# A change to a kernel

A Trainium2 kernel in raw Bass. Each change is traced through the code before it is run; then its result is given, and at the end why.

## The inputs

From the reference program:

~~~python
D_MODEL = 1024
BATCH = 1
SEQ = 256
DEPTH = 2
CTX_LEN = 256
GRID_W = 64
N_EVEN = (DEPTH + 1) // 2
N_ODD = DEPTH // 2
EPS = 1e-6
LRU_WIDTH = D_MODEL
LRU_BLOCKS = 16
LRU_BLOCK = LRU_WIDTH // LRU_BLOCKS
LRU_C = 8.0
CONV_WIDTH = 4
CONV_LEFT = 2
DN_HEADS = 8
DN_DK = 128
DN_DV = 128
DN_CHUNK = 64
DN_QKV = DN_HEADS * (2 * DN_DK + DN_DV)
GATE_COL_SCALE = 0.1
EVEN_SPLITS = [LRU_WIDTH, 2 * LRU_WIDTH, 2 * LRU_WIDTH + DN_QKV, 2 * LRU_WIDTH + DN_QKV + DN_HEADS * DN_DV,
               2 * LRU_WIDTH + DN_QKV + DN_HEADS * DN_DV + 2 * DN_HEADS]
EVEN_IN_COLS = 2 * LRU_WIDTH + DN_QKV + DN_HEADS * DN_DV + 4 * DN_HEADS
EVEN_MIX = LRU_WIDTH + DN_HEADS * DN_DV
N_Q_HEADS = 8
N_KV_HEADS = 4
Q_PER_KV = N_Q_HEADS // N_KV_HEADS
HEAD_DIM = 128
ROPE_AXIS_DIM = HEAD_DIM // 2
ROPE_THETA = 10000.0
Q_BLOCK = 128
ATT_COLS = (N_Q_HEADS + 2 * N_KV_HEADS) * HEAD_DIM
D_FF = 4 * D_MODEL
kernel_name = 'hybrid_rglru_gdn_gqa_prefix_dit'
F32 = jnp.float32
~~~

The reference program's inputs, by name, type and shape:

~~~text
x: float32 [1, 256, 1024]
c: float32 [1, 1024]
ctx: float32 [1, 256, 1024]
c_ctx: float32 [1024]
norm_mix_g: float32 [2, 1024]
norm_mlp_g: float32 [2, 1024]
w_mod: float32 [2, 1024, 6144]
b_mod: float32 [2, 6144]
mlp_w1: float32 [2, 1024, 4096]
mlp_w2: float32 [2, 4096, 1024]
even_w_in: float32 [1, 1024, 6176]
lru_conv_w: float32 [1, 4, 1024]
lru_conv_b: float32 [1, 1024]
lru_w_a: float32 [1, 2, 16, 64, 64]
lru_b_a: float32 [1, 2, 1024]
lru_w_i: float32 [1, 2, 16, 64, 64]
lru_b_i: float32 [1, 2, 1024]
lru_lambda: float32 [1, 2, 1024]
dn_conv_w: float32 [1, 4, 3072]
dn_a_log: float32 [1, 2, 8]
dn_dt_bias: float32 [1, 2, 8]
dn_norm_g: float32 [1, 128]
even_w_out: float32 [1, 2048, 1024]
attn_w_qkv: float32 [1, 1024, 2048]
attn_q_norm_g: float32 [1, 128]
attn_k_norm_g: float32 [1, 128]
attn_w_o: float32 [1, 1024, 1024]
final_norm_g: float32 [1024]
~~~

## The kernel

This version passes the check below. Parts that the changes do not touch are left out, as marked.

~~~python
from contextlib import ExitStack
import numpy as np
import concourse.bass as bass
from concourse import mybir
F32 = mybir.dt.float32
F32R = mybir.dt.float32r
ACT = mybir.ActivationFunctionType
ALU = mybir.AluOpType
ENG = mybir.EngineType
P = 128
D = 1024
KT = D // P
T = 512
CTX = 256
NT = T // P
# ... lines 16 to 22 left out
MOD_BATCH, MOD_ALL = 8, 48
PRIME_SPLIT, PRIME_EVAC, PRIME_SLOT, PRIME_MOD, PRIME_HID = 4, 4, 2, 4, 4
CONST_AT = {}
def make_consts():
# ... lines 27 to 36 left out
    half = P // 4
# ... lines 38 to 72 left out
        for half in (0, 1):
# ... lines 74 to 89 left out
def build(nc, a, out):
    ctx = ExitStack()
    with ctx:
# ... lines 93 to 114 left out
        beta = place("beta", [NT, 16])
        gate_raw = place("gate_raw", [NT, 32])
        g_log = place("g_log", [NT, 16])
        neg_eg = place("neg_eg", [NT, 16])
        e_rest = place("e_rest", [NT, 16])
# ... lines 120 to 132 left out
        qkv = F("qkv", 0, [24, T])
# ... lines 134 to 155 left out
        d_n = F("d_n", 80, [2, 4, P])
        d_t = F("d_t", 84, [2, 4, P])
        d_tt = F("d_tt", 88, [2, 4, P])
        d_at = F("d_at", 92, [2, 4, P])
        d_gu = F("d_gu", 96, [2, 4, P])
        d_vd = F("d_vd", 96, [2, 4, P])
        d_dt = F("d_dt", 100, [2, 4, P])
        d_vn = F("d_vn", 100, [2, 4, P])
        d_eg = F("d_eg", 104, [2, 4, P])
        d_qd = F("d_qd", 108, [2, 4, P])
        d_s = F("d_s", 112, [2, 4, P])
        d_r = F("d_r", 116, [2, 4, P])
        d_pc = F("d_pc", 120, [2, 4, P // 2])
# ... lines 169 to 171 left out
        k_tok = at("k_tok", mod_off + 8192, [2, 4, P])
        v_tok = at("v_tok", mod_off + 8192 + 4096, [2, 4, P])
# ... lines 174 to 191 left out
        bank = [ctx.enter_context(nc.psum_tensor(f"bank{i}", [P, 512], F32)) for i in range(8)]
        MODB, X0, X1, X2 = 4, 5, 6, 7
        def C(name):
            lo_, hi_ = CONST_AT[name]
            return cst[:, lo_:hi_]
# ... lines 197 to 238 left out
        l2 = {x: sem(f"l2_{x}") for x in ("sq", "ss", "rs", "out")}
# ... lines 240 to 243 left out
        p_tok, a_tok = sem("p_tok"), sem("a_tok")
        v_gu = sem("v_gu")
        p_dt, a_dt = sem("p_dt"), sem("a_dt")
        p_kk = sem("p_kk")
        v_n = sem("v_n")
        v_tt = sem("v_tt")
        p_x1, a_t1 = sem("p_x1"), sem("a_t1")
        v_at = sem("v_at")
        p_ks = sem("p_ks")
        v_r = sem("v_r")
        p_p, v_pc = sem("p_p"), sem("v_pc")
        p_tp, v_t = sem("p_tp"), sem("v_t")
        p_x, a_tt = sem("p_x"), sem("a_tt")
        p_vn, v_vn, v_vd = sem("p_vn"), sem("v_vn"), sem("v_vd")
        p_o, a_o, v_o = sem("p_o"), sem("a_o"), sem("v_o")
        p_s, v_s = sem("p_s"), sem("v_s")
        v_s0 = sem("v_s0")
# ... lines 261 to 263 left out
        p_pt, a_pt, p_pv, a_ah, v_al = sem("p_pt"), sem("a_pt"), sem("p_pv"), sem("a_ah"), sem("v_al")
        v_y, p_y, a_y, s_out = sem("v_y"), sem("p_y"), sem("a_y"), sem("s_out")
        norm_sems = {}
        for n in ("mix0", "mlp0", "mix1", "mlp1", "fin"):
            norm_sems[n] = {x: sem(f"{n}_{x}") for x in ("sq", "ss", "rt", "t", "hi", "lo")}
# ... lines 269 to 279 stand in the diff
                return v_.rearrange("p a (b two s) -> p (a b) two s", two=2, s=s_)[:, :, g]
            return v_.rearrange("p (b two s) -> p b two s", two=2, s=s_)[:, :, g]
        block = ctx.enter_context(nc.Block())
        w_dram = {"w_in": a["even_w_in"][0], "w_out": a["even_w_out"][0], "w_qkv": a["attn_w_qkv"][0], "w_o": a["attn_w_o"][0],
                  "w1_0": a["mlp_w1"][0], "w1_1": a["mlp_w1"][1], "w2_0": a["mlp_w2"][0], "w2_1": a["mlp_w2"][1]}
        @block.sync
        def _(sp):
            def rows(dst, r0, src, n):
                sp.dma_start(dst[r0:r0 + n, :], src).then_inc(s_in, 16)
# ... lines 289 to 323 left out
            for s in ORDER:
# ... lines 325 to 331 left out
                if s["name"] == "up00":
                    sp.wait_ge(mod_t, MOD_ALL // MOD_BATCH)
# ... lines 334 to 342 left out
                if s["name"] == "out":
# ... lines 344 to 347 left out
                    sp.wait_ge(mod_used, 2 * MOD_ALL + PRIME_MOD)
# ... lines 349 to 357 left out
        def _(pool):
# ... lines 359 to 361 left out
        def _(act):
# ... lines 363 to 368 left out
            def mod_copy(b):
                act.wait_ge(mod_used, 2 * MOD_BATCH * (b + 1) + PRIME_MOD)
                act.activation(mod_row[:, :], bank[MODB][:, :], ACT.Copy).then_inc(mod_rows, 1)
# ... lines 372 to 444 left out
            def norm(sems_, layer, which, c0, before=None):
                n = T - c0
                segs = [x for x in SEGS if x[1] >= c0]
                for k in range(KT):
                    if before:
                        act.wait_ge(evac_done, 2 * SEG[before]["pair"] + k + 1 + PRIME_EVAC)
                    act.activation(n_sq[:, k, 0:n], xT[:, k, c0:T], ACT.Square).then_inc(sems_["sq"], 1)
                act.preload_act_table_set("natural_log_exp_and_others")
                act.wait_ge(sems_["ss"], KT)
                alink(act.activation(n_rt[:, 0:n], bank[X0][:, 0:n], ACT.Ln, scale=1.0 / D, bias=C("eps")))
                act.activation(n_rs[:, 0:n], n_rt[:, 0:n], ACT.Exp, scale=-0.5).then_inc(sems_["rt"], 1)
# ... lines 456 to 461 left out
                for k in range(KT):
                    act.wait_ge(sems_["t"], k + 1)
                    for v, t0, t1 in segs:
                        sh = modv[:, layer, 3 * which, k, v:v + 1]
                        act.activation(h_hi[:, k, t0:t1], n_t[:, k % 4, t0 - c0:t1 - c0], ACT.Identity, bias=sh)\
                           .then_inc(sems_["hi"], 1)
# ... lines 468 to 470 left out
            for k in range(0, KT, 2):
                act.wait_ge(s_xps, k + 1)
                act.activation(xT[:, k], bank[X1][:, :], ACT.Copy).then_inc(s_xa, 1)
# ... lines 474 to 477 left out
            act.activation(wg_hi[:, :, :], wg[:, :, :], ACT.Copy).then_inc(s_gate, 1)
# ... lines 479 to 482 left out
            act.activation(gate_raw[:, :, :], gp, ACT.Copy).then_inc(s_gate, 1)
# ... lines 484 to 488 left out
            act.activation(gate_bias[:, 1, :], gate_bias[:, 1, :], ACT.Exp).then_inc(s_gate, 1)
# ... lines 490 to 492 left out
            act.activation(e_rest[:, :, :], bank[X1][:, 64:128].rearrange("p (n c) -> p n c", c=16), ACT.Exp).then_inc(s_gate, 1)
            for b in range(4):
# ... lines 495 to 506 left out
                for d in range(2):
                    for tt in range(2):
# ... lines 509 to 512 left out
                        act.activation(l_a[:, j], l_a[:, j], ACT.Exp, scale=cc).then_inc(l_exp, 1)
                act.wait_ge(l_w, b + 1)
                act.activation(l_t[:, :, :], l_t[:, :, :], ACT.Sqrt, scale=-1.0).then_inc(l_sqrt, 1)
            def rstd(sems_, tiles, scale):
                act.preload_act_table_set("natural_log_exp_and_others")
                for i in range(len(tiles) + 1):
                    if i < len(tiles):
                        if i >= 2:
                            act.wait_ge(sems_["ss"], i - 1)
                        x_, n = tiles[i]
                        act.activation(sq2[:, i % 2, 0:n], x_, ACT.Square).then_inc(sems_["sq"], 1)
                    if i >= 1:
                        j = i - 1
                        n = tiles[j][1]
                        act.wait_ge(sems_["ss"], j + 1)
                        if j >= 2:
                            act.wait_ge(sems_["out"], j - 1)
                        alink(act.activation(rt2[:, j % 2, 0:n], bank[(X0, X1)[j % 2]][:, 0:n], ACT.Ln, scale=scale, bias=C("eps")))
                        act.activation(rs2[:, j % 2, 0:n], rt2[:, j % 2, 0:n], ACT.Exp, scale=-0.5).then_inc(sems_["rs"], 1)
# ... lines 532 to 570 stand in the diff
            for t_ in range(16):
                if t_ == 8:
                    rstd(dnn, [(qkv[:, 16 + h], T) for h in range(8)], 1.0 / P)
                if t_ >= 8:
                    act.wait_ge(dnn["out"], t_ - 8 + 1)
                act.activation(mix_hi[:, t_], xc[:, t_] if t_ < 8 else qkv[:, 8 + t_], ACT.Copy).then_inc(s_mix_hi, 1)
            segment(SEG["out"])
            def mlp(layer, last):
                nm = f"mlp{layer}"
                norm(norm_sems[nm], layer, 1, 0 if layer == 0 else CTX, ("out", "wo")[layer])
                for half in (0, 1):
                    segment(SEG[f"up{layer}{half}"])
# ... lines 583 to 589 left out
            for h in range(4):
                act.wait_ge(p_v1, h + 1)
                act.activation(v1_tok[:, h].rearrange("p a c -> p (a c)"), bank[(X2, 3)[h % 2]][:, :], ACT.Copy).then_inc(a_v1, 1)
            def heads_out(h):
                act.wait_ge(p_pv, 2 * h + 2)
                act.activation(att_hi[:, h, CTX:T], bank[(X0, X1)[h % 2]][:, 0:T - CTX], ACT.Copy).then_inc(a_ah, 1)
            for i in range(17):
# ... lines 597 to 602 left out
                if i >= 1:
# ... lines 604 to 607 left out
                    act.activation(probT[:, j % 2].rearrange("p a c -> p (a c)"), bank[2 + j % 2][:, :], ACT.Copy).then_inc(a_pt, 1)
# ... lines 609 to 614 left out
            for i in range(4):
                act.wait_ge(p_y, i + 1)
                act.activation(o_tok[:, i // 2, (i % 2) * 512:(i % 2) * 512 + 512], bank[i][:, :], ACT.Copy).then_inc(a_y, 1)
        @block.vector
        def _(dve):
            dve.sem_inc(split_done, PRIME_SPLIT)
            dve.sem_inc(evac_done, PRIME_EVAC)
            dve.sem_inc(hid_done, PRIME_HID)
            def link(ins):
                dcount[0] += 1
                ins.then_inc(link_d, 1)
                dve.wait_ge(link_d, dcount[0])
            def split_lo(u, j):
                dve.wait_ge(hi_ready, u + 1)
                dve.tensor_tensor(w_lo[:, j % SPLIT], raw[:, j % RAW], w_hi[:, j % SPLIT].bitcast(F32),
                                  ALU.subtract).then_inc(split_done, 1)
# ... lines 631 to 634 left out
            def segment(s, last=False):
                per_body = 2 * s["upp"]
                name = s["name"]
                def evac(it, pair):
                    ps_done = it * per_body + (s["unit"] + (pair + 1) * s["upp"] + PRIME_SLOT)
                    if name in ("xr", "qkv"):
                        buf, cn, nt_, base_, cb = (xc, "conv_w", 8, 0, 0) if name == "xr" else (qkv, "dn_conv", 24, 8, 24)
                        cb = 2 * s["pair"]
                        for n, (j, o0, i0, w_) in enumerate(((1, 1, 0, 255), (0, 2, 0, 254), (3, 0, 1, 255))):
                            for t in range(2):
# ... lines 645 to 651 left out
                                ins = dve.scalar_tensor_tensor(
# ... lines 653 to 672 left out
                    else:
# ... lines 674 to 676 left out
                        for t in range(2):
                            tl = it * 4 + (2 * pair + t)
                            for v, t0, t1 in SEGS:
# ... lines 680 to 682 left out
                                ins = dve.scalar_tensor_tensor(
# ... lines 684 to 703 left out
            def evac_mod(b):
                dve.wait_ge(mod_t, b + 1)
                for half in range(2):
                    t_ = 16 * b + 8 * half
                    ps = bank[MODB][:, 256 * half:256 * half + 256].rearrange("p (i g w) -> p g i w", i=2, g=4)[:, :, :, 0:2]
                    b_ = V("b_mod", t_, 8).rearrange("p (g i) -> p g i", i=2).unsqueeze(3).to_broadcast([P, 4, 2, 2])
                    o_ = modv[:, :, :, :, :].rearrange("p l a k v -> p (l a k) v")[:, t_:t_ + 8]
                    link(dve.tensor_tensor(o_.rearrange("p (g i) v -> p g i v", i=2), ps, b_, ALU.add))
                dve.sem_inc(s_mod, 1)
# ... lines 713 to 716 left out
            def norm(sems_, layer, which, c0):
                n = T - c0
                segs = [x for x in SEGS if x[1] >= c0]
                dve.wait_ge(sems_["rt"], 1)
                if which is None:
                    return
                def scaled(k):
                    if k >= 4:
                        dve.wait_ge(sems_["lo"], k - 3)
                    for i, (v, t0, t1) in enumerate(segs):
                        ins = dve.scalar_tensor_tensor(out=n_t[:, k % 4, t0 - c0:t1 - c0], in0=xT[:, k, t0:t1],
                                                       scalar=gain[:, layer, which, k, v:v + 1],
                                                       in1=n_rs[:, t0 - c0:t1 - c0], op0=ALU.mult, op1=ALU.mult)
                    ins.then_inc(sems_["t"], 1)
                def low(k):
                    dve.wait_ge(sems_["hi"], len(segs) * (k + 1))
                    for v, t0, t1 in segs:
                        ins = dve.scalar_tensor_tensor(out=h_lo[:, k, t0:t1], in0=n_t[:, k % 4, t0 - c0:t1 - c0],
                                                       scalar=modv[:, layer, 3 * which, k, v:v + 1],
                                                       in1=h_hi[:, k, t0:t1].bitcast(F32), op0=ALU.add, op1=ALU.subtract)
                    ins.then_inc(sems_["lo"], 1)
# ... lines 738 to 746 left out
            dve.tensor_copy(vec[:, VEC_C:VEC_C + 96], bank[X0][:, 2 * P:2 * P + 96]).then_inc(s_vec, 1)
            for k in range(1, KT, 2):
                dve.wait_ge(s_xps, k + 1)
                dve.tensor_copy(xT[:, k], bank[X2][:, :]).then_inc(s_xd, 1)
# ... lines 751 to 757 left out
            dve.tensor_tensor(wg_lo[:, :, :], wg[:, :, :], wg_hi[:, :, :].bitcast(F32), ALU.subtract).then_inc(s_gate, 1)
# ... lines 759 to 770 left out
            link(dve.tensor_tensor(sp_a[:, :], sp_a[:, :], sp_b[:, :], ALU.mult))
            link(dve.tensor_tensor(sp_b[:, :], sp_a[:, :], sp_a[:, :], ALU.mult))
            link(dve.tensor_scalar(sp_p[:, :], sp_b[:, :], 1.0 / 17, None, ALU.mult))
            for n in range(15, 1, -2):
                link(dve.scalar_tensor_tensor(out=sp_p[:, :], in0=sp_p[:, :], scalar=1.0 / n, in1=sp_b[:, :], op0=ALU.add,
                                              op1=ALU.mult))
            link(dve.scalar_tensor_tensor(out=sp_p[:, :], in0=sp_p[:, :], scalar=1.0, in1=sp_a[:, :], op0=ALU.add, op1=ALU.mult))
            link(dve.tensor_scalar(sp_x[:, :], sp_x[:, :], 0.0, None, ALU.max))
            link(dve.scalar_tensor_tensor(out=sp_x[:, :], in0=sp_p[:, :], scalar=2.0, in1=sp_x[:, :], op0=ALU.mult, op1=ALU.add))
            link(dve.scalar_tensor_tensor(out=g_log[:, :, :], in0=sp_x[:, 0:64].rearrange("p (n c) -> p n c", c=16), scalar=-1.0,
                                          in1=gate_bias[:, 1, :].unsqueeze(1).to_broadcast([P, NT, 16]), op0=ALU.mult,
                                          op1=ALU.mult))
# ... lines 783 to 788 stand in the diff
                                         op1=ALU.mult).then_inc(l_w, 1)
                for d in range(2):
                    ins = dve.tensor_tensor(l_i[:, 2 * d:2 * d + 2], l_i[:, 2 * d:2 * d + 2], xc[:, 2 * b:2 * b + 2], ALU.mult)
                link(ins)
                dve.wait_ge(l_sqrt, b + 1)
                link(dve.tensor_tensor(l_i[:, :, :], l_i[:, :, :], l_t[:, :, :], ALU.mult))
                for tt in range(2):
                    dve.tensor_tensor_scan(l_q[:, tt], l_a[:, tt], l_i[:, tt], 0.0, ALU.mult, ALU.add)
                    j = 2 + tt
                    ins = dve.tensor_tensor_scan(l_q[:, j, CTX - 1::-1], l_a[:, j, CTX - 1::-1], l_i[:, j, CTX - 1::-1],
                                                 0.0, ALU.mult, ALU.add)
                link(ins)
                for tt in range(2):
                    j = 2 + tt
                    ins = dve.tensor_tensor_scan(l_q[:, j, T - 1:CTX - 1:-1], l_a[:, j, T - 1:CTX - 1:-1],
                                                 l_i[:, j, T - 1:CTX - 1:-1], l_q[:, j, 0:1], ALU.mult, ALU.add)
# ... lines 805 to 902 stand in the diff
            make_gain(1, 1)
            for t_ in range(8):
                dve.wait_ge(s_mix_hi, t_ + 1)
                dve.tensor_tensor(mix_lo[:, t_], xc[:, t_], mix_hi[:, t_].bitcast(F32), ALU.subtract).then_inc(s_mix_lo, 1)
            for h in range(8):
                dve.wait_ge(dnn["rs"], h + 1)
                y_ = qkv[:, 16 + h]
                link(dve.scalar_tensor_tensor(out=y_, in0=y_, scalar=V("dn_g"), in1=rs2[:, h % 2], op0=ALU.mult, op1=ALU.mult))
                dve.tensor_tensor(y_, y_, siluz[:, h], ALU.mult).then_inc(dnn["out"], 1)
            for h in range(8):
                dve.wait_ge(s_mix_hi, 9 + h)
                dve.tensor_tensor(mix_lo[:, 8 + h], qkv[:, 16 + h], mix_hi[:, 8 + h].bitcast(F32), ALU.subtract)\
# ... lines 915 to 925 left out
            for i in range(12):
                dve.wait_ge(qkn["rs"], i + 1)
                y_, n, gn = (q1[:, i], T - CTX, "q_g") if i < 8 else (k1[:, i - 8], T, "k_g")
# ... lines 929 to 931 left out
            for i in range(6):
                b_ = i % 2
                y_ = q1[:, 2 * i:2 * i + 2, :] if i < 4 else k1[:, 2 * i - 8:2 * i - 6, CTX:T]
# ... lines 935 to 938 left out
                dve.tensor_tensor(y_, rope_a[:, b_], rope_b[:, b_], ALU.add).then_inc(v_rope, 1)
            def head_low(h):
                dve.wait_ge(a_ah, h + 1)
                dve.tensor_tensor(att_lo[:, h, CTX:T], bank[(X0, X1)[h % 2]][:, 0:T - CTX], att_hi[:, h, CTX:T].bitcast(F32),
                                  ALU.subtract).then_inc(v_al, 1)
# ... lines 944 to 962 left out
        def _(pe):
            pe.sem_inc(slot_free, PRIME_SLOT)
            pe.sem_inc(mod_used, PRIME_MOD)
# ... lines 966 to 973 left out
            def mod_flip(b):
                pe.wait_ge(mod_rows, b + 1)
                for i in range(4):
                    mm = pe.transpose(bank[MODB][:, i * P:(i + 1) * P], mod_row[:, i * P:(i + 1) * P], C("ident"))
# ... lines 978 to 985 stand in the diff
                    mod_unit(m, m % RAW, c % 4, c // 4 * UNIT_C)
                    mod_next[0] += 1
            def segment(s, hi, lo, n0, ready=None):
                per_body = 2 * s["upp"]
# ... lines 990 to 1011 left out
            def sumsq(sems_, n):
                for k in range(KT):
                    pe.wait_ge(sems_["sq"], k + 1)
                    pe.matmul(bank[X0][:, 0:n], C("ones"), n_sq[:, k, 0:n], start=(k == 0), stop=(k == KT - 1))\
                      .then_inc(sems_["ss"], 1)
# ... lines 1017 to 1019 left out
            pe.transpose(bank[X0][:, 2 * P:2 * P + 96], rowsC[0:96, :], C("ident")[0:96, 0:96]).then_inc(s_rows, 1)
# ... lines 1021 to 1053 left out
            for t_ in range(8):
                if t_ >= 1:
                    pe.wait_ge(l_sig, 4 * t_)
                for d in range(2):
                    for g in range(2):
                        mm = pe.matmul(bank[2 * d + g][:, :], lru_w[:, 2 * d + g, t_], xc[:, t_], start=True, stop=True)
                mm.then_inc(s_lps, 1)
# ... lines 1061 to 1176 stand in the diff
            segment(SEG["out"], mix_hi, mix_lo, 0)
            def mlp(layer, last):
                nm, n0 = f"mlp{layer}", 0 if layer == 0 else CTX
                sumsq(norm_sems[nm], T - n0)
                for half in (0, 1):
                    s_ = SEG[f"up{layer}{half}"]
                    segment(s_, h_hi, h_lo, n0, normed(nm) if half == 0 else None)
                    segment(SEG[f"down{layer}{half}"], hid_hi, hid_lo, n0,
# ... lines 1185 to 1199 left out
            for i in range(6):
                if i >= 2:
                    pe.wait_ge(v_rope, i - 1)
                y_ = q1[:, 2 * i:2 * i + 2, :] if i < 4 else k1[:, 2 * i - 8:2 * i - 6, CTX:T]
                pe.matmul(bank[i % 2][:, :], C("rot"), y_, start=True, stop=True).then_inc(p_rot, 1)
            pe.wait_ge(v_rope, 6)
            pe.wait_ge(a_v1, 4)
            def scores(i):
                if i >= 2:
                    pe.wait_ge(a_ex, i - 1)
                h, qt = i // 2, i % 2
                pe.matmul(bank[i % 2][:, :], q1[:, h, qt * P:(qt + 1) * P], k1[:, h // 2], start=True, stop=True).then_inc(p_sc, 1)
# ... lines 1212 to 1261 left out
~~~

## The check

Each version is built for the chip and then run in the instruction-level simulator with its race detector on. The run must end, and the outputs must be finite and agree with the reference within bounds. A version can fail by a data race, a semaphore race, a deadlock, NaN or inf, wrong values, a read of memory that it has not written, or a refusal by the build. The simulator fills memory that was never written with NaN and refuses most reads of bytes that still belong to an earlier tile.

## Change 1, to the kernel above

~~~diff
--- before.py
+++ after.py
@@ -269,11 +269,17 @@
         dcount = [0]
         acount = [0]
         STEPS = [(hg, st, (st, (1, 0, 3, 2)[st])) for hg in range(2) for st in range(4)]
-        MOD_TURN = {2: 3, 5: 4}
+        HALVES = 2 * len(STEPS)
+        MOD_TURN = 8
         LEVELS = (2, 4, 8, 16, 32, 64)
         BA, BB, BC = (0, 2), (1, 3), (X0, X1)
-        def lev(ss, l, g):
-            return (ss * len(LEVELS) + l) * 2 + g + 1
+        def half(q):
+            hg, st, chunk = STEPS[q // 2]
+            return q % 2, 4 * hg, st, chunk[q % 2]
+        def lev(q, l):
+            return q * len(LEVELS) + l + 1
+        def out_count(q):
+            return 2 * (q // 4) + q % 2 + 1
         def half_cols(buf, g, a_, s_):
             v_ = buf[:, g, a_] if a_ is not None else buf[:, g]
             if a_ is None:
@@ -532,39 +538,50 @@
             act.wait_ge(l_out, 8)
             act.wait_ge(evac_done, 2 * SEG["out"]["pair"] + PRIME_EVAC)
             act.wait_ge(s_silu, 24)
+            mod_copy(2)
             rstd(l2, [(qkv[:, t_], T) for t_ in range(16)], 1.0)
-            mod_copy(2)
-            for ss, (hg, st, chunk) in enumerate(STEPS):
-                if ss in MOD_TURN:
-                    mod_copy(MOD_TURN[ss])
-                seg_ = st // 2
-                if st % 2 == 0:
-                    for i in range(4):
-                        n = i // 2
-                        act.wait_ge(p_tok, (ss // 2) * 4 + i + 1)
-                        dst = (k_tok, v_tok)[i % 2][:, n].rearrange("p a c -> p (a c)")
-                        act.activation(dst, bank[(X2, X0)[i % 2]][:, :], ACT.Copy).then_inc(a_tok, 1)
-                for g in range(2):
-                    q_ = 2 * ss + g
-                    act.wait_ge(p_dt, q_ + 1)
-                    if ss >= 1:
-                        act.wait_ge(v_s, q_ - 1)
-                    act.activation(d_dt[:, g].rearrange("p a c -> p (a c)"), bank[BA[g]][:, :], ACT.Exp)
-                    act.activation(d_eg[:, g].rearrange("p a c -> p (a c)"), bank[BB[g]][:, :], ACT.Exp).then_inc(a_dt, 1)
-                for g in range(2):
-                    q_ = 2 * ss + g
-                    act.wait_ge(p_x1, q_ + 1)
-                    act.activation(d_t[:, g].rearrange("p a c -> p (a c)"), bank[BB[g]][:, :], ACT.Copy).then_inc(a_t1, 1)
+            mod_copy(3)
+            def flat(ap):
+                return ap.rearrange("p a c -> p (a c)")
+            def tokens(i):
+                act.wait_ge(p_tok, i + 1)
+                act.activation(flat((v_tok, k_tok)[i % 4 // 2][:, i % 2]), bank[X2][:, :], ACT.Copy).then_inc(a_tok, 1)
+            def decays(q):
+                g = q % 2
+                act.wait_ge(p_dt, q + 1)
+                if q >= 2:
+                    act.wait_ge(v_s, q - 1)
+                act.activation(flat(d_dt[:, g]), bank[BA[g]][:, :], ACT.Exp)
+                act.activation(flat(d_eg[:, g]), bank[BB[g]][:, :], ACT.Exp).then_inc(a_dt, 1)
+            def pairs(q):
+                act.wait_ge(p_x1, q + 1)
+                act.activation(flat(d_t[:, q % 2]), bank[BB[q % 2]][:, :], ACT.Copy).then_inc(a_t1, 1)
+            tokens(0)
+            tokens(1)
+            decays(0)
+            pairs(0)
+            for q in range(HALVES + 1):
+                this, tail, prep = q < HALVES, q >= 1, q + 1 < HALVES
+                if q == MOD_TURN:
+                    mod_copy(4)
                 for l in range(len(LEVELS)):
-                    for g in range(2):
-                        act.wait_ge(p_x, lev(ss, l, g))
-                        act.activation(d_tt[:, g].rearrange("p a c -> p (a c)"), bank[BB[g]][:, :], ACT.Copy).then_inc(a_tt, 1)
-                if st % 2 == 0:
-                    for g in range(2):
-                        act.wait_ge(p_o, 2 * ss + g + 1)
-                        n = chunk[g]
-                        act.activation(qkv[:, 16 + 4 * hg:20 + 4 * hg, n * P:(n + 1) * P],
-                                       bank[BB[g]][:, :].rearrange("p (a c) -> p a c", a=4), ACT.Copy).then_inc(a_o, 1)
+                    if this and l in (2, 4) and q % 4 == 0:
+                        tokens(q + 1 + l // 2)
+                    if prep and l in (2, 4) and q % 4 == 3:
+                        tokens(q + l // 2)
+                    if this:
+                        act.wait_ge(p_x, lev(q, l))
+                        act.activation(flat(d_tt[:, q % 2]), bank[BB[q % 2]][:, :], ACT.Copy).then_inc(a_tt, 1)
+                    if l == 1 and tail:
+                        g, h0, st, n = half(q - 1)
+                        if st % 2 == 0:
+                            act.wait_ge(p_o, q)
+                            act.activation(qkv[:, 16 + h0:20 + h0, n * P:(n + 1) * P],
+                                           bank[BB[g]][:, :].rearrange("p (a c) -> p a c", a=4), ACT.Copy).then_inc(a_o, 1)
+                    if l == 2 and prep:
+                        decays(q + 1)
+                    if l == 4 and prep:
+                        pairs(q + 1)
             mod_copy(5)
             act.wait_ge(v_o, 8)
             act.wait_ge(v_s, 16)
@@ -783,6 +800,8 @@
             dve.tensor_scalar(lru_c, lru_c, -LRU_C, None, ALU.mult).then_inc(s_gate, 1)
             segment(SEG["yr"])
             for b in range(4):
+                if b == 3:
+                    evac_mod(1)
                 dve.wait_ge(l_exp, 4 * (b + 1))
                 link(dve.tensor_tensor(l_q[:, :, :], l_a[:, :, :], l_a[:, :, :], ALU.mult))
                 dve.scalar_tensor_tensor(out=l_t[:, :, :], in0=l_q[:, :, :], scalar=1.0, in1=l_t[:, :, :], op0=ALU.add,
@@ -805,98 +824,126 @@
                 link(ins)
                 link(dve.tensor_tensor(l_q[:, 0:2], l_q[:, 0:2], l_q[:, 2:4], ALU.add))
                 dve.tensor_tensor(xc[:, 2 * b:2 * b + 2], l_q[:, 0:2], gy[:, 2 * b:2 * b + 2], ALU.mult).then_inc(l_out, 2)
-                if b == 2:
-                    evac_mod(1)
             dve.wait_ge(s_gate, 7)
             link(dve.tensor_scalar(neg_eg[:, :, :], neg_eg[:, :, :], -1.0, None, ALU.mult))
+            evac_mod(2)
             for t_ in range(16):
                 dve.wait_ge(l2["rs"], t_ + 1)
                 dve.scalar_tensor_tensor(out=qkv[:, t_], in0=qkv[:, t_], scalar=float(P) ** -0.5 if t_ < 8 else 1.0,
                                          in1=rs2[:, t_ % 2], op0=ALU.mult, op1=ALU.mult).then_inc(l2["out"], 1)
-            evac_mod(2)
-            for ss, (hg, st, chunk) in enumerate(STEPS):
-                heads = slice(4 * hg, 4 * hg + 4)
-                def cols(buf, g):
-                    n = chunk[g]
-                    return buf[:, n, 8 * g + 4 * hg:8 * g + 4 * hg + 4].unsqueeze(2).to_broadcast([P, 4, P])
-                def mask(name, w_=P):
-                    return C(name).unsqueeze(1).to_broadcast([P, 4, w_])
-                def flat(ap):
-                    return ap.rearrange("p a c -> p (a c)")
-                def ps4(b_, c0_=0, w_=P):
-                    return bank[b_][:, c0_:c0_ + 4 * w_].rearrange("p (a c) -> p a c", a=4)
+            evac_mod(3)
+            def cols(buf, q):
+                g, h0, st, n = half(q)
+                return buf[:, n, 8 * g + h0:8 * g + h0 + 4].unsqueeze(2).to_broadcast([P, 4, P])
+            def mask(name, w_=P):
+                return C(name).unsqueeze(1).to_broadcast([P, 4, w_])
+            def ps4(b_, c0_=0, w_=P):
+                return bank[b_][:, c0_:c0_ + 4 * w_].rearrange("p (a c) -> p a c", a=4)
+            def log_gates(q):
+                g, h0, st, n = half(q)
                 if st == 0:
-                    if ss:
-                        dve.wait_ge(p_s, 2 * ss)
-                    link(dve.memset(d_s[:, :, :, :], 0.0))
-                    if ss == 0:
-                        dve.wait_ge(l2["out"], 16)
-                        dve.sem_inc(v_s0, 1)
-                for g in range(2):
-                    if ss:
-                        dve.wait_ge(p_s, 2 * ss - 1 + g)
-                    dve.tensor_tensor(d_gu[:, g], mask(("le", "ge")[g]), cols(g_log, g), ALU.mult).then_inc(v_gu, 1)
-                for g in range(2):
-                    q_ = 2 * ss + g
-                    dve.wait_ge(a_dt, q_ + 1)
-                    dve.wait_ge(p_kk, 2 * q_ + 1)
-                    for a_ in range(4):
-                        ins = dve.scalar_tensor_tensor(out=d_n[:, g, a_], in0=bank[BC[g]][:, a_ * P:(a_ + 1) * P],
-                                                       scalar=beta[:, chunk[g], 8 * g + 4 * hg + a_:8 * g + 4 * hg + a_ + 1],
-                                                       in1=d_dt[:, g, a_], op0=ALU.mult, op1=ALU.mult)
-                    ins.then_inc(v_n, 1)
-                    dve.wait_ge(v_n, q_ + 1)
-                    link(dve.tensor_tensor(d_r[:, g], d_n[:, g], mask(("pair_f", "pair_r")[g]), ALU.mult))
-                    dve.tensor_tensor(d_tt[:, g], mask("ident"), d_r[:, g], ALU.subtract).then_inc(v_tt, 1)
-                for g in range(2):
-                    q_ = 2 * ss + g
-                    n = chunk[g]
-                    dve.wait_ge(p_kk, 2 * q_ + 2)
-                    link(dve.tensor_tensor(d_at[:, g], ps4(BA[g]), d_dt[:, g], ALU.mult))
-                    dve.tensor_tensor(d_qd[:, g], qkv[:, heads, n * P:(n + 1) * P], d_eg[:, g], ALU.mult)
-                    dve.tensor_tensor(d_at[:, g], d_at[:, g], mask(("le", "ge")[g]), ALU.mult).then_inc(v_at, 1)
+                    link(dve.memset(d_s[:, g], 0.0))
+                if q >= 2:
+                    dve.wait_ge(p_s, q - 1)
+                dve.tensor_tensor(d_gu[:, g], mask(("le", "ge")[g]), cols(g_log, q), ALU.mult).then_inc(v_gu, 1)
+            def system(q):
+                g, h0, st, n = half(q)
+                dve.wait_ge(a_dt, q + 1)
+                dve.wait_ge(p_kk, 2 * q + 1)
+                for a_ in range(4):
+                    c_ = 8 * g + h0 + a_
+                    ins = dve.scalar_tensor_tensor(out=d_n[:, g, a_], in0=bank[BC[g]][:, a_ * P:(a_ + 1) * P],
+                                                   scalar=beta[:, n, c_:c_ + 1], in1=d_dt[:, g, a_], op0=ALU.mult, op1=ALU.mult)
+                ins.then_inc(v_n, 1)
+            def pairs(q):
+                g = q % 2
+                dve.wait_ge(v_n, q + 1)
+                link(dve.tensor_tensor(d_r[:, g], d_n[:, g], mask(("pair_f", "pair_r")[g]), ALU.mult))
+                dve.tensor_tensor(d_tt[:, g], mask("ident"), d_r[:, g], ALU.subtract).then_inc(v_tt, 1)
+            def scores(q):
+                dve.wait_ge(p_kk, 2 * q + 2)
+                link(dve.tensor_tensor(d_at[:, q % 2], ps4(BA[q % 2]), d_dt[:, q % 2], ALU.mult))
+            def decayed_q(q):
+                g, h0, st, n = half(q)
+                dve.tensor_tensor(d_qd[:, g], qkv[:, h0:h0 + 4, n * P:(n + 1) * P], d_eg[:, g], ALU.mult)
+            def masked_scores(q):
+                g = q % 2
+                dve.tensor_tensor(d_at[:, g], d_at[:, g], mask(("le", "ge")[g]), ALU.mult).then_inc(v_at, 1)
+            def rest_of_v(q):
+                g, h0, st, n = half(q)
+                dve.wait_ge(p_ks, q + 1)
+                dve.wait_ge(a_tok, q // 4 * 4 + 2)
+                for a_ in range(4):
+                    c_ = 8 * g + h0 + a_
+                    ins = dve.scalar_tensor_tensor(out=d_r[:, g, a_], in0=bank[BC[g]][:, a_ * P:(a_ + 1) * P],
+                                                   scalar=neg_eg[:, n, c_:c_ + 1], in1=v_tok[:, n % 2, a_],
+                                                   op0=ALU.mult, op1=ALU.add)
+                ins.then_inc(v_r, 1)
+            def values(q):
+                g = q % 2
+                dve.wait_ge(p_vn, q + 1)
+                dve.tensor_tensor(d_vn[:, g], ps4(BA[g]), cols(beta, q), ALU.mult).then_inc(v_vn, 1)
+                dve.wait_ge(v_vn, q + 1)
+                dve.tensor_tensor(d_vd[:, g], d_vn[:, g], cols(e_rest, q), ALU.mult).then_inc(v_vd, 1)
+            def add_output(q):
+                g, h0, st, n = half(q)
+                dve.wait_ge(p_o, q + 1)
+                dve.wait_ge(a_o, 2 * (q // 4) + 2)
+                y_ = qkv[:, 16 + h0:20 + h0, n * P:(n + 1) * P]
+                dve.tensor_tensor(y_, y_, ps4(BB[g]), ALU.add).then_inc(v_o, 1)
+            def state(q):
+                g = q % 2
+                dve.wait_ge(p_s, q + 1)
+                last_col = (P - 1, 0)[g]
+                for a_ in range(4):
+                    ins = dve.scalar_tensor_tensor(out=d_s[:, g, a_], in0=d_s[:, g, a_],
+                                                   scalar=d_eg[:, g, a_, last_col:last_col + 1],
+                                                   in1=bank[BC[g]][:, a_ * P:(a_ + 1) * P], op0=ALU.mult, op1=ALU.add)
+                ins.then_inc(v_s, 1)
+                dve.wait_ge(v_s, q + 1)
+            dve.wait_ge(l2["out"], 16)
+            dve.sem_inc(v_s0, 1)
+            log_gates(0)
+            system(0)
+            pairs(0)
+            scores(0)
+            decayed_q(0)
+            masked_scores(0)
+            for q in range(HALVES + 1):
+                this, tail, prep = q < HALVES, q >= 1, q + 1 < HALVES
+                g = q % 2
                 for l, s_ in enumerate(LEVELS):
-                    for g in range(2):
-                        dve.wait_ge(p_p, lev(ss, l, g))
+                    if this:
+                        dve.wait_ge(p_p, lev(q, l))
                         dve.tensor_tensor(d_pc[:, g], ps4(BA[g], 0, P // 2), mask(f"m{s_}_" + "fr"[g], P // 2), ALU.mult)\
                            .then_inc(v_pc, 1)
-                    if l == 0:
-                        for g in range(2):
-                            dve.wait_ge(p_ks, 2 * ss + g + 1)
-                            dve.wait_ge(a_tok, 4 * (ss // 2 + 1))
-                            for a_ in range(4):
-                                c_ = 8 * g + 4 * hg + a_
-                                ins = dve.scalar_tensor_tensor(out=d_r[:, g, a_], in0=bank[BC[g]][:, a_ * P:(a_ + 1) * P],
-                                                               scalar=neg_eg[:, chunk[g], c_:c_ + 1], in1=v_tok[:, chunk[g] % 2, a_],
-                                                               op0=ALU.mult, op1=ALU.add)
-                            ins.then_inc(v_r, 1)
-                    for g in range(2):
-                        dve.wait_ge(p_tp, lev(ss, l, g))
+                    if l == 0 and this:
+                        rest_of_v(q)
+                    if l == 2 and tail:
+                        state(q - 1)
+                    if l == 2 and prep:
+                        log_gates(q + 1)
+                    if l == 3 and prep:
+                        system(q + 1)
+                    if l == 4 and prep:
+                        scores(q + 1)
+                    if l == 5 and prep:
+                        masked_scores(q + 1)
+                    if this:
+                        dve.wait_ge(p_tp, lev(q, l))
                         y_ = half_cols(d_t, g, None, s_)
                         x_ = bank[BA[g]][:, 256:512].rearrange("p (b s) -> p b s", s=s_)
                         dve.tensor_tensor(y_, y_, x_, ALU.subtract).then_inc(v_t, 1)
-                if ss in MOD_TURN:
-                    evac_mod(MOD_TURN[ss])
-                for g in range(2):
-                    dve.wait_ge(p_vn, 2 * ss + g + 1)
-                    dve.tensor_tensor(d_vn[:, g], ps4(BA[g]), cols(beta, g), ALU.mult).then_inc(v_vn, 1)
-                    dve.wait_ge(v_vn, 2 * ss + g + 1)
-                    dve.tensor_tensor(d_vd[:, g], d_vn[:, g], cols(e_rest, g), ALU.mult).then_inc(v_vd, 1)
-                for g in range(2):
-                    dve.wait_ge(p_s, 2 * ss + g + 1)
-                    last_col = (P - 1, 0)[g]
-                    for a_ in range(4):
-                        ins = dve.scalar_tensor_tensor(out=d_s[:, g, a_], in0=d_s[:, g, a_],
-                                                       scalar=d_eg[:, g, a_, last_col:last_col + 1],
-                                                       in1=bank[BC[g]][:, a_ * P:(a_ + 1) * P], op0=ALU.mult, op1=ALU.add)
-                    ins.then_inc(v_s, 1)
-                    dve.wait_ge(v_s, 2 * ss + g + 1)
-                if st % 2 == 1:
-                    for g in range(2):
-                        n = chunk[g]
-                        y_ = qkv[:, 16 + 4 * hg:20 + 4 * hg, n * P:(n + 1) * P]
-                        dve.wait_ge(a_o, 2 * (ss // 2) + 2)
-                        dve.tensor_tensor(y_, y_, ps4(BB[g]), ALU.add).then_inc(v_o, 1)
+                    if l == 0 and tail:
+                        values(q - 1)
+                    if l == 1 and tail and half(q - 1)[2] % 2 == 1:
+                        add_output(q - 1)
+                    if l == 1 and q == MOD_TURN:
+                        evac_mod(4)
+                    if l == 3 and prep:
+                        pairs(q + 1)
+                    if l == 4 and prep:
+                        decayed_q(q + 1)
             evac_mod(5)
             make_gain(0, 1)
             make_gain(1, 0)
@@ -978,8 +1025,7 @@
                 mm.then_inc(mod_t, 1)
             mod_next = [0]
             def mod_filler(n):
-                for _ in range(n):
-                    m = mod_next[0]
+                for m in range(mod_next[0], min(mod_next[0] + n, 2 * MOD_ALL)):
                     b, c = m // (2 * MOD_BATCH), m // 2 % MOD_BATCH
                     if b and m % (2 * MOD_BATCH) == 0:
                         pe.wait_ge(s_mod, b)
@@ -1061,116 +1107,142 @@
                 if t_ == 4:
                     mod_flip(1)
                 mod_filler((0, 7, 3, 6, 0, 0, 0, 16)[t_])
-            def sums(sems_, widths):
+            def sums(sems_, widths, filler=0):
                 for i, n in enumerate(widths):
                     pe.wait_ge(sems_["sq"], i + 1)
                     if i >= 2:
                         pe.wait_ge(sems_["rs"], i - 1)
                     pe.matmul(bank[(X0, X1)[i % 2]][:, 0:n], C("ones"), sq2[:, i % 2, 0:n], start=True, stop=True)\
                       .then_inc(sems_["ss"], 1)
+                    mod_filler(filler)
             pe.wait_ge(s_gate, 7)
-            sums(l2, [T] * 16)
+            mod_flip(2)
+            sums(l2, [T] * 16, 1)
             pe.wait_ge(l2["rs"], 16)
-            mod_flip(2)
+            mod_flip(3)
             pe.wait_ge(v_s0, 1)
-            for ss, (hg, st, chunk) in enumerate(STEPS):
-                fill = (0,) * 5 if ss in MOD_TURN else (2, 2, 2, 1, 1)
-                def feat(tile0, a_, g):
-                    n = chunk[g]
-                    return qkv[:, tile0 + 4 * hg + a_, n * P:(n + 1) * P]
-                if st % 2 == 0:
-                    for i in range(4):
-                        n = st + i // 2
-                        if i >= 2:
-                            pe.wait_ge(a_tok, (ss // 2) * 4 + i - 1)
-                        elif ss:
-                            pe.wait_ge(v_s, 2 * ss)
-                            pe.wait_ge(v_o, 2 * (ss // 2))
-                        for a_ in range(4):
-                            mm = pe.transpose(bank[(X2, X0)[i % 2]][:, a_ * P:(a_ + 1) * P],
-                                              qkv[:, (8, 16)[i % 2] + 4 * hg + a_, n * P:(n + 1) * P], C("ident"))
-                        mm.then_inc(p_tok, 1)
-                for g in range(2):
-                    pe.wait_ge(v_gu, 2 * ss + g + 1)
-                    if ss:
-                        pe.wait_ge(a_o, 2 * ((ss + 1) // 2))
-                        if ss >= 2:
-                            pe.wait_ge(v_o, 2 * (ss // 2))
-                    gu = d_gu[:, g].rearrange("p a c -> p (a c)")
-                    pe.matmul(bank[BA[g]][:, :], C(("gt", "lt")[g]), gu, start=True, stop=True)
-                    pe.matmul(bank[BB[g]][:, :], C("ones"), gu, start=True, stop=True).then_inc(p_dt, 1)
-                if ss in MOD_TURN:
-                    mod_flip(MOD_TURN[ss])
-                mod_filler(fill[0])
-                for g in range(2):
-                    q_ = 2 * ss + g
-                    if st % 2 == 0:
-                        pe.wait_ge(a_tok, 4 * (ss // 2 + 1))
-                    if ss:
-                        pe.wait_ge(v_s, q_ - 1)
-                    for a_ in range(4):
-                        mm = pe.matmul(bank[BC[g]][:, a_ * P:(a_ + 1) * P], feat(8, a_, g), feat(8, a_, g), start=True, stop=True)
-                    mm.then_inc(p_kk, 1)
-                    pe.wait_ge(a_dt, q_ + 1)
-                    for a_ in range(4):
-                        mm = pe.matmul(bank[BA[g]][:, a_ * P:(a_ + 1) * P], feat(8, a_, g), feat(0, a_, g), start=True, stop=True)
-                    mm.then_inc(p_kk, 1)
-                mod_filler(fill[1])
-                for g in range(2):
-                    pe.wait_ge(v_tt, 2 * ss + g + 1)
-                    for a_ in range(4):
-                        mm = pe.transpose(bank[BB[g]][:, a_ * P:(a_ + 1) * P], d_tt[:, g, a_], C("ident"))
-                    mm.then_inc(p_x1, 1)
-                for g in range(2):
-                    for a_ in range(4):
-                        mm = pe.matmul(bank[BC[g]][:, a_ * P:(a_ + 1) * P], feat(8, a_, g), d_s[:, g, a_], start=True, stop=True)
-                    mm.then_inc(p_ks, 1)
-                mod_filler(fill[2])
-                def first_product(l, g):
-                    for a_ in range(4):
-                        mm = pe.matmul(bank[BA[g]][:, a_ * 64:a_ * 64 + 64], d_n[:, g, a_], half_cols(d_t, g, a_, LEVELS[l]),
-                                       start=True, stop=True)
-                    mm.then_inc(p_p, 1)
-                for g in range(2):
-                    pe.wait_ge(a_t1, 2 * ss + g + 1)
-                    pe.wait_ge(v_at, 2 * ss + g + 1)
-                    first_product(0, g)
+            def feat(tile0, a_, q):
+                g, h0, st, n = half(q)
+                return qkv[:, tile0 + h0 + a_, n * P:(n + 1) * P]
+            def four(b_, lhsT, rhs, c0_=0, w_=P):
+                for a_ in range(4):
+                    mm = pe.matmul(bank[b_][:, c0_ + a_ * w_:c0_ + (a_ + 1) * w_], lhsT(a_), rhs(a_), start=True, stop=True)
+                return mm
+            def tokens(i):
+                q = i // 4 * 4
+                g, h0, st, n = half(q)
+                n += i % 2
+                if i:
+                    pe.wait_ge(a_tok, i)
+                if i % 4 < 2 and q:
+                    pe.wait_ge(v_r, q)
+                for a_ in range(4):
+                    mm = pe.transpose(bank[X2][:, a_ * P:(a_ + 1) * P],
+                                      qkv[:, (16, 8)[i % 4 // 2] + h0 + a_, n * P:(n + 1) * P], C("ident"))
+                mm.then_inc(p_tok, 1)
+            def decays(q):
+                g = q % 2
+                pe.wait_ge(v_gu, q + 1)
+                if q >= 2:
+                    pe.wait_ge((a_o, v_o)[half(q - 2)[2] % 2], out_count(q - 2))
+                gu = d_gu[:, g].rearrange("p a c -> p (a c)")
+                pe.matmul(bank[BA[g]][:, :], C(("gt", "lt")[g]), gu, start=True, stop=True)
+                pe.matmul(bank[BB[g]][:, :], C("ones"), gu, start=True, stop=True).then_inc(p_dt, 1)
+            def k_k(q):
+                if q >= 2:
+                    pe.wait_ge(v_s, q - 1)
+                four(BC[q % 2], lambda a_: feat(8, a_, q), lambda a_: feat(8, a_, q)).then_inc(p_kk, 1)
+            def k_q(q):
+                pe.wait_ge(a_dt, q + 1)
+                four(BA[q % 2], lambda a_: feat(8, a_, q), lambda a_: feat(0, a_, q)).then_inc(p_kk, 1)
+            def pairs(q):
+                pe.wait_ge(v_tt, q + 1)
+                for a_ in range(4):
+                    mm = pe.transpose(bank[BB[q % 2]][:, a_ * P:(a_ + 1) * P], d_tt[:, q % 2, a_], C("ident"))
+                mm.then_inc(p_x1, 1)
+            def k_state(q):
+                four(BC[q % 2], lambda a_: feat(8, a_, q), lambda a_: d_s[:, q % 2, a_]).then_inc(p_ks, 1)
+            def first_product(q, l):
+                g = q % 2
+                if l == 0:
+                    pe.wait_ge(a_t1, q + 1)
+                    pe.wait_ge(v_at, q + 1)
+                four(BA[g], lambda a_: d_n[:, g, a_], lambda a_: half_cols(d_t, g, a_, LEVELS[l]), 0, 64).then_inc(p_p, 1)
+            def second_product(q, l):
+                g = q % 2
+                pe.wait_ge(v_pc, lev(q, l))
+                if l:
+                    pe.wait_ge(a_tt, lev(q, l - 1))
+                four(BA[g], lambda a_: d_tt[:, g, a_], lambda a_: d_pc[:, g, a_], 256, 64).then_inc(p_tp, 1)
+            def flip(q, l):
+                pe.wait_ge(v_t, lev(q, l))
+                if l + 1 < len(LEVELS):
+                    first_product(q, l + 1)
+                for a_ in range(4):
+                    mm = pe.transpose(bank[BB[q % 2]][:, a_ * P:(a_ + 1) * P], d_t[:, q % 2, a_], C("ident"))
+                mm.then_inc(p_x, 1)
+            def values(q):
+                g = q % 2
+                pe.wait_ge(a_tt, lev(q, len(LEVELS) - 1))
+                pe.wait_ge(v_r, q + 1)
+                four(BA[g], lambda a_: d_tt[:, g, a_], lambda a_: d_r[:, g, a_]).then_inc(p_vn, 1)
+            def outputs(q):
+                g = q % 2
+                pe.wait_ge(v_vn, q + 1)
+                for a_ in range(4):
+                    o_ = bank[BB[g]][:, a_ * P:(a_ + 1) * P]
+                    pe.matmul(o_, d_vn[:, g, a_], d_at[:, g, a_], start=True, stop=False)
+                    mm = pe.matmul(o_, d_s[:, g, a_], d_qd[:, g, a_], start=False, stop=True)
+                mm.then_inc(p_o, 1)
+            def state(q):
+                g, h0, st, n = half(q)
+                pe.wait_ge(v_vd, q + 1)
+                pe.wait_ge(a_tok, q // 4 * 4 + 4)
+                four(BC[g], lambda a_: k_tok[:, n % 2, a_], lambda a_: d_vd[:, g, a_]).then_inc(p_s, 1)
+            tokens(0)
+            tokens(1)
+            decays(0)
+            k_k(0)
+            k_q(0)
+            pairs(0)
+            k_state(0)
+            first_product(0, 0)
+            for q in range(HALVES + 1):
+                this, tail, prep = q < HALVES, q >= 1, q + 1 < HALVES
                 for l in range(len(LEVELS)):
-                    for g in range(2):
-                        pe.wait_ge(v_pc, lev(ss, l, g))
-                        if l:
-                            pe.wait_ge(a_tt, lev(ss, l - 1, g))
-                        for a_ in range(4):
-                            mm = pe.matmul(bank[BA[g]][:, 256 + a_ * 64:256 + a_ * 64 + 64], d_tt[:, g, a_], d_pc[:, g, a_],
-                                           start=True, stop=True)
-                        mm.then_inc(p_tp, 1)
-                    for g in range(2):
-                        pe.wait_ge(v_t, lev(ss, l, g))
-                        if l + 1 < len(LEVELS):
-                            first_product(l + 1, g)
-                        for a_ in range(4):
-                            mm = pe.transpose(bank[BB[g]][:, a_ * P:(a_ + 1) * P], d_t[:, g, a_], C("ident"))
-                        mm.then_inc(p_x, 1)
-                for g in range(2):
-                    pe.wait_ge(a_tt, lev(ss, len(LEVELS) - 1, g))
-                    pe.wait_ge(v_r, 2 * ss + g + 1)
-                    for a_ in range(4):
-                        mm = pe.matmul(bank[BA[g]][:, a_ * P:(a_ + 1) * P], d_tt[:, g, a_], d_r[:, g, a_], start=True, stop=True)
-                    mm.then_inc(p_vn, 1)
-                mod_filler(fill[3])
-                for g in range(2):
-                    pe.wait_ge(v_vn, 2 * ss + g + 1)
-                    for a_ in range(4):
-                        o_ = bank[BB[g]][:, a_ * P:(a_ + 1) * P]
-                        pe.matmul(o_, d_vn[:, g, a_], d_at[:, g, a_], start=True, stop=False)
-                        mm = pe.matmul(o_, d_s[:, g, a_], d_qd[:, g, a_], start=False, stop=True)
-                    mm.then_inc(p_o, 1)
-                    pe.wait_ge(v_vd, 2 * ss + g + 1)
-                    for a_ in range(4):
-                        mm = pe.matmul(bank[BC[g]][:, a_ * P:(a_ + 1) * P], k_tok[:, chunk[g] % 2, a_], d_vd[:, g, a_],
-                                       start=True, stop=True)
-                    mm.then_inc(p_s, 1)
-                mod_filler(fill[4])
+                    if this:
+                        second_product(q, l)
+                    if l == 0 and tail:
+                        values(q - 1)
+                    if l == 1 and tail:
+                        outputs(q - 1)
+                    if l in (2, 4) and this:
+                        if q % 4 == 0:
+                            tokens(q + 1 + l // 2)
+                        elif q % 4 == 3 and prep:
+                            tokens(q + l // 2)
+                        else:
+                            mod_filler(1)
+                    if l == 3 and prep:
+                        k_k(q + 1)
+                    if l == 5 and prep:
+                        k_state(q + 1)
+                    if this:
+                        flip(q, l)
+                    if l == 0 and q == MOD_TURN:
+                        mod_flip(4)
+                    elif l == 0 and this:
+                        mod_filler(1)
+                    if l == 1 and tail:
+                        state(q - 1)
+                    if l == 2 and prep:
+                        decays(q + 1)
+                    if l == 3 and prep:
+                        k_q(q + 1)
+                    if l == 4 and prep:
+                        pairs(q + 1)
+                    if l == 5 and prep:
+                        first_product(q + 1, 0)
             mod_flip(5)
             sums(dnn, [T] * 8)
             pe.wait_ge(s_mix_lo, 16)
~~~

### Trace

1. Hunks in order.
- Helpers: `HALVES` = 16, `MOD_TURN` = 8, new `half`, `lev(q,l)` = 6q+l+1, `out_count`.
- ACT: `mod_copy(2)` moves before `rstd`, `mod_copy(3)` after it. The step loop becomes half-steps q = 0..16 with `tokens`, `decays`, `pairs`, touching d_dt, d_eg, d_t, d_tt, k_tok, v_tok, qkv and banks 0-3 and 7.
- DVE, LRU: `evac_mod(1)` moves from the end of b=2 to the start of b=3.
- DVE, delta: `evac_mod(2)`/`(3)` bracket the l2 loop, then the pipelined half-steps touch d_gu, d_n, d_r, d_tt, d_at, d_qd, d_pc, d_t, d_vn, d_vd and d_s.
- PE: `mod_filler` is capped at 96, `sums` gains a filler, and the delta loop is pipelined over banks BA=(0,2), BB=(1,3), BC=(5,6), X2=7.

2. Helpers. q=0,1 give st 0, chunks 0,1. q=2,3 give st 1, chunks 1,0. q=4,5 give st 2, chunks 2,3. `out_count`: q=0,1 → 1,2 on a_o; q=2,3 → 1,2 on v_o; q=4,5 → 3,4 on a_o. These match increments made once per q in q order. The name `half` is also a loop variable, but in the printed lines only inside `segments`, `mlp` and `evac_mod`, and a plain variable in `make_consts`, each its own scope. The left-out lines cannot be checked for this.

3. `evac_mod(1)`: the end of body b=2 and the start of body b=3 are the same point of the DVE stream, so nothing moves.

4. Modulation count. The old loop ran six steps of 2+2+2+1+1 = 8 fillers, 48 in all, for blocks 3 to 5. So 48 units precede it, m=48. Before `sums`, `mod_flip(2)` waits mod_rows 3. ACT's `mod_copy(2)` waits mod_used 48+4, which the LRU loop has supplied, and it stands before `rstd`, so no cycle forms. DVE `evac_mod(2)` waits mod_t 3 before any l2["rs"] wait. The first filler, m=48, waits `s_mod` 3, which that evac gives. Sixteen sums with one filler reach m=64. `mod_copy(3)` waits 68, `mod_flip(3)` follows, and `evac_mod(3)` gives s_mod 4.

5. Fillers in the loop. q=0: 1; q=1: 3; q=2: 3; q=3: 1; q=4..7 the same 8. Total 16, m=80 after q=7. At q=8 ACT's `mod_copy(4)` waits 84, PE flips at l=0, DVE evacuates at l=1. q=9 l=0 begins m=80 with s_mod 5. Then 3+3+1+1+3+3+3 = 17, since q=15 has `prep` false and falls to the else branch. Does the 17th run unit 96? `min(mod_next[0] + n, 2 * MOD_ALL)` makes that range empty. `mod_copy(5)` waits 100, met. The raw-ring loads are left out; the printed SP waits concern only the total.

6. Tokens. Start: 0,1. q=0: `q + 1 + l // 2` gives 2,3. q=3: 4,5. q=4: 6,7. q=7: 8,9. q=8: 10,11. q=11: 12,13. q=12: 14,15. ACT follows the same list. Could v_tok be overwritten early? tokens(4) and (5) wait `v_r` 4, after `rest_of_v(3)`. `rest_of_v(4)` waits a_tok 6. k_tok: state(3) is on PE at q=4 l=1, tokens(6) at q=4 l=2. The Trainium skill (TensorE page) says matmuls complete in program order, so p_tok 7 follows the read, and ACT writes after p_tok. state(0) waits a_tok 4, issued during q=0. X2 has one writer, and each reuse waits `a_tok, i`. The v transposes of chunks 0,1 precede the output copy into qkv 16+ through p_o.

7. Can a deadlock form in a middle trip, q=5?
- l=0: PE second(5,0) needs v_pc 31. values(4) needs a_tt 30, done by ACT at q=4 l=5, and v_r 5. flip needs v_t 31. DVE gives v_pc, v_r, v_t, then values(4), needing p_vn 5 already issued.
- l=1: outputs(4) needs v_vn 5; ACT takes p_x then p_o 5. PE state(4) needs v_vd 5 and a_tok 8.
- l=2: DVE state(4) needs p_s 5, then log_gates(6). PE decays(6) needs v_gu 7 and a_o 3 = `out_count(4)`. ACT decays needs p_dt 7 and v_s 5.
- l=3: PE k_k(6) precedes flip; DVE system(6) needs a_dt 7, p_kk 13. Then k_q gives p_kk 14, and pairs(6) gives v_tt 7.
- l=4: scores takes p_kk 14; PE transposes, ACT fills d_t.
- l=5: masked_scores gives v_at 7, k_state(6) p_ks 7, first_product needs a_t1 7, v_at 7.
Every awaited increment stands earlier in its producer's stream.

8. Last trip, q=16: values(15), outputs(15), state(15) on PE. DVE does values, add_output (a_o 8, p_o 16), state (v_s 16). st=3 is odd, so ACT copies nothing. v_o totals 8, as ACT's closing wait asks.

9. Same-parity aliases, tail q-1 against prep q+1. d_gu/d_vd at 96: `log_gates(q+1)` waits p_s q, after PE's read of d_vd. d_dt/d_vn at 100: ACT overwrites after v_s q, past outputs(q-1) and the d_vd product. d_eg: the state's last-column read also precedes v_s. d_at, d_qd: written at l=4, while p_s q at l=2 covers the outputs reads. d_qd has no increment of its own, but `masked_scores` follows it on DVE, a strict FIFO, and carries v_at. d_n: last read precedes p_tp(q-1,5). d_r and d_tt: p_vn q closes both. d_t: ACT saw p_x(q-1,5).

10. d_s. Memset for q=0 precedes v_gu 1, and decays(0) precedes k_state(0). For q+1=8, memset of half 0 follows state(6) with its v_s wait, and v_gu 9 precedes k_state(8). Same for half 1 at 9. k_state(q+1) reads the new state after k_k's `v_s` q.

11. Banks. BA: values(q-1) follows v_t(q-1,5); decays(q+1) follows v_gu q+2, after the DVE read; k_q follows a_dt; first_product follows v_at. BB: outputs follows a_tt; decays waits `(a_o, v_o)[...]`; pairs follow k_q's a_dt wait. BC: k_k waits v_s; k_state follows pairs' v_tt, hence v_n; state follows v_r. Bank 5 or 6 at q=0 follows l2["rs"] 16. MODB: flip follows mod_rows, the next block follows s_mod. Bank collision is thereby excluded on each.

12. DVE read-after-write: d_r and d_at have `link`, d_n has `wait_ge(v_n)`, d_vn `wait_ge(v_vn)`, d_s `wait_ge(v_s)`. No vector operation takes two PSUM tensors.

13. Weighing: no fault was reached. The riskiest new access is decays(q+1) writing BA/BB while tail q-1 drains; it is closed by `pe.wait_ge((a_o, v_o)[half(q - 2)[2] % 2], out_count(q - 2))` with v_gu. What remains uncertain is the left-out ring loads and hidden uses of renamed helpers. The forecast is a pass.

Verdict before the run: it passes the check (chance of passing: 88 in 100).

### Result

The version passed the check.

## Why change 1 passed

A near version deadlocked:

~~~text
DeadlockException: Deadlock detected!
simulate(): machine quiescent with 12 timeline(s) still parked — deadlock:
  Core 0: DVE waits for PE, PE waits for DVE.
  The program has branches, so an instruction said to be still to come may never run.
  Core 0: DVE is stuck at I-5157 (TensorTensor, kernel.py:918): p_p (Sem173) is 95 and must be >= 96. PE I-10371 (Matmult, kernel.py:1130) would add 1, but comes 8 instructions after I-10362, where PE is stuck.
[cut]
~~~

From that version to this one:

~~~diff
--- before.py
+++ after.py
@@ -1026,6 +1026,5 @@
             mod_next = [0]
             def mod_filler(n):
-                for _ in range(n):
-                    m = mod_next[0]
+                for m in range(mod_next[0], min(mod_next[0] + n, 2 * MOD_ALL)):
                     b, c = m // (2 * MOD_BATCH), m // 2 % MOD_BATCH
                     if b and m % (2 * MOD_BATCH) == 0:
~~~

The weakest place is the number of PE fillers. In the new loop q=0..7 take 16 and q=9..15 take 3+3+1+1+3+3+3 = 17, because at q=15 `prep` is false and l=2 and l=4 fall to `mod_filler(1)`. With 48 units owed when `mod_flip(2)` is reached and 16 in `sums(l2, [T] * 16, 1)`, the last call asks for unit 96, one past `2 * MOD_ALL`. The range ending in `min(mod_next[0] + n, 2 * MOD_ALL)` makes that call empty.

The near version had `for _ in range(n)` with `m = mod_next[0]`. Unit 96 gives b=6 and remainder 0, so PE would execute `pe.wait_ge(s_mod, 6)`. The sixth increment comes from `evac_mod(5)`, which DVE reaches only after its loop. The call stands at q=15, l=4, ahead of `flip(15, 4)`, whose `first_product(15, 5)` gives p_p = `lev(15, 5)` = 96. The message shows DVE at p_p 95, needing 96, with the supplying matmul 8 instructions beyond PE's stop. The line that names PE's wait is not printed, but the message says that PE waits for DVE, and at that place, by this count, `s_mod` is the increment that DVE still owes. The rule comes from the code: a wait must not need an increment that stands behind it in the cycle.

The trace in hindsight. The forecast was right. Step 5 decided it: it counted 17 fillers from unit 80, placed the extra one at q=15 and found the capped range empty. It did not say what unit 96 would have waited on, and step 13 ranked `decays(q+1)` as riskiest, while the near run broke at the filler count. The 48 earlier units in step 4 were inferred from the old loop, since only part of the earlier fillers is printed; the near run's stop fits that count. The left-out ring loads and hidden uses of `half`, left open in steps 2, 5 and 13, are settled for the simulator by the pass, which settles nothing about the chip.

To carry over. When filler work is spread over a pipelined loop, total the calls over every trip, the last one's else branches included, against the number of units. Then check what semaphore wait a surplus call would meet.
